# Two-layer trunk with S5, convolution, two attentions and a feed-forward block

A Trainium2 kernel in Tile, and a series of changes to it. Each change is traced through the code, then its result is given.

The kernel keeps the activations transposed in `xs_`, as eight tiles of 128 channels by 512 tokens, and runs two layers of `mixing` and `ffn` before a final normalization stored to `outT`. Calls on `V`, `A`, `T`, `X` and `GP` only record operations in a `_Plan`; `run` then chooses an order, an engine and a slot or PSUM bank for each, and `emit` issues them in that order. Most matrix weights arrive by DMA and are split by `wget` into high and low `F32R` parts, and `mm3` accumulates three products per contraction tile in one PSUM bank. SBUF buffers come in three classes with limits of 51, 18 and 16 slots, and there are eight PSUM banks. Tile adds the semaphores between the emitted instructions from the buffers each one reads and writes.

## The inputs

The reference program's inputs, by name, type and shape:

~~~text
x: float32 [1, 512, 1024]
attn_norm_g: float32 [2, 1024]
w_in: float32 [2, 1024, 1696]
s5_lam_re: float32 [2, 2, 16, 64]
s5_lam_im: float32 [2, 2, 16, 64]
s5_log_step: float32 [2, 2, 16]
s5_b_re: float32 [2, 2, 16, 64, 16]
s5_b_im: float32 [2, 2, 16, 64, 16]
s5_c_re: float32 [2, 2, 16, 16, 64]
s5_c_im: float32 [2, 2, 16, 16, 64]
s5_d: float32 [2, 256]
s5_w_glu: float32 [2, 256, 256]
s5_b_glu: float32 [2, 256]
conv_dw_w: float32 [2, 31, 256]
conv_dw_b: float32 [2, 256]
conv_ln_g: float32 [2, 256]
conv_ln_b: float32 [2, 256]
mla_q_norm_g: float32 [2, 256]
mla_w_uq: float32 [2, 256, 384]
mla_kv_norm_g: float32 [2, 128]
mla_w_ukv: float32 [2, 128, 512]
gqa_q_norm_g: float32 [2, 64]
gqa_k_norm_g: float32 [2, 64]
mix_norm_g: float32 [2, 4, 256]
w_out: float32 [2, 1024, 1024]
ffn_norm_g: float32 [2, 1024]
ffn_w_up: float32 [2, 1024, 5632]
ffn_conv_w: float32 [2, 3, 5632]
ffn_conv_b: float32 [2, 5632]
ffn_w_down: float32 [2, 2816, 1024]
final_norm_g: float32 [1024]
~~~

## The kernel

This version passes the check below. Parts that the changes do not touch are left out, as marked.

~~~python
import math
from contextlib import ExitStack
import concourse.bass as bass
import concourse.tile as tile
from concourse import mybir
from concourse._compat import with_exitstack
F32 = mybir.dt.float32
F32R = mybir.dt.float32r
I32 = mybir.dt.int32
AF = mybir.ActivationFunctionType
ALU = mybir.AluOpType
AX = mybir.AxisListType
PSUM = bass.MemoryType.PSUM
DRAM = bass.MemoryType.DRAM
P = 128
D = 1024
S = 512
L = 2
KT = D // P
DFF = 2816
NPAIR = DFF // P
PARTS = (6, 6, 6, 4)
OUTP = ((3,), (0, 1, 2))
CAPS = (3, 4, 4)
ORDER = ("SGMCpsgmyc", "SGMCsgmyc")
FAST = False
KEEPP = False
XPE = False
PE_TAPS = (0, 0)
EXPO = 'V'
NATIVE = ()
EARLY = (1, 0)
POST = False
CONV_PE = ((False, False), (False, False))
NOISE = 0.0
SEED = 0
EPS = 1e-6
G = 16
NS = 8
NC_ = S // NS
CK = 31
VEC = {}
_off = 0
for _n, _w in (
    ("attn_g", 8), ("ffn_g", 8), ("s5_d", 2), ("glu_b", 2), ("dw_w", 2 * CK), ("dw_t", 64), ("dw_b", 2),
    ("ln_g", 2), ("ln_b", 2), ("qn_g", 2), ("kvn_g", 1), ("gq_g", 1), ("gk_g", 1),
    ("mix_g", 8), ("fc_w", 3 * 2 * NPAIR), ("fc_b", 2 * NPAIR),
):
    VEC[_n] = (_off, _w)
    _off += _w
VECW = _off
CST = {}
_off = 0
for _n, _w in (
    ("ident", P), ("ones", P), ("blk", P), ("perm_g", P), ("perm_m", P),
    ("cos_g", S), ("sin_g", S), ("cos_m", S), ("sin_m", S), ("cmask", 64),
):
    CST[_n] = (_off, _w)
    _off += _w
CSTW = _off
NSLOT = 51
NBIG = 18
SLOTW = S + 3
XW = S + 32
S5W = 3 * G + 4 * G * 16
def _window(ap, dims, offset):
    return bass.AP(tensor=ap.tensor, offset=ap.offset + offset, ap=dims)
class _Ap:
    def __init__(self, base, chain, proto):
        self.base, self.chain, self.proto = base, chain, proto
    @property
    def shape(self):
        return self.proto.shape
    def _do(self, name, *a, **k):
        return _Ap(self.base, self.chain + ((name, a, k),), getattr(self.proto, name)(*a, **k))
    def __getitem__(self, i):
        return self._do("__getitem__", i)
    def rearrange(self, *a, **k):
        return self._do("rearrange", *a, **k)
    def bitcast(self, d):
        return self._do("bitcast", d)
    def window(self, dims, offset):
        return _Ap(self.base, self.chain + (("window", (dims, offset), {}),), _window(self.proto, dims, offset))
    def unsqueeze(self, d):
        return self._do("unsqueeze", d)
    def to_broadcast(self, s):
        return self._do("to_broadcast", s)
    def real(self):
        r = self.base.ap
        for name, a, k in self.chain:
            r = _window(r, *a) if name == "window" else getattr(r, name)(*a, **k)
        return r
class _Buf:
    def __init__(self, space, shape, dtype, words, ap=None):
        self.space, self.shape, self.dtype, self.words, self.ap = space, shape, dtype, words, ap
        self.writer, self.readers, self.users, self.at, self.cap = None, [], 0, None, None
class _Op:
    __slots__ = ("idx", "alts", "outs", "ins", "deps", "succ", "ndep", "ready", "rank", "bias", "eng", "done", "t0", "bufs")
def _free(ap):
    n = 1
    for d in ap.shape[1:]:
        n *= d
    return n
class _Plan:
    SETS = {"Exp": "exp", "Ln": "ln", "Tanh": "exp", "Sigmoid": "sig", "Silu": "silu", "Gelu_apprx_tanh": "gelu",
            "Sin": "silu"}
    def __init__(self, tc, pool, slots, banks, proto):
        self.tc, self.nc, self.pool = tc, tc.nc, pool
        self.slots, self.banks, self.proto = slots, banks, proto
        self.ops = []
        self.V, self.A, self.T, self.X, self.G = (_Eng(self, e) for e in ("V", "A", "T", "X", "G"))
        self.bias = 0
        self.made = 0
    def buf(self, space, shape, dtype, cap=None):
        words = 1
        for d in shape[1:]:
            words *= d
        if space != "ps":
            space = "t" if words <= 64 else "s" if words <= SLOTW else "b"
        b = _Buf(space, list(shape), dtype, words)
        b.cap = cap
        base = self.banks[0] if space == "ps" else self.proto
        return _Ap(b, (), self._view(base[:, :].bitcast(dtype), b))
    def _view(self, base, b):
        ap = base[0:b.shape[0], 0:b.words]
        if len(b.shape) > 2:
            names = "abcdef"[:len(b.shape) - 1]
            ap = ap.rearrange(f"p ({' '.join(names)}) -> p {' '.join(names)}",
                              **{c: s for c, s in zip(names, b.shape[1:])})
        return ap
    def _make(self, b):
        if b.space == "ps":
            b.ap = self._view(self.banks[b.at[1]], b)
            return
        cls, j = b.at
        self.made += 1
        t = self.pool.tile([128, b.words], b.dtype, tag=f"{cls}{j}", name=f"v{self.made}_{cls}{j}")
        b.ap = self._view(t, b)
    def fixed(self, ap):
        b = _Buf("fixed", list(ap.shape), None, 0, ap)
        return _Ap(b, (), ap)
    def add(self, alts):
        op = _Op()
        op.idx, op.alts = len(self.ops), alts
# ... lines 145 to 169 left out
        return op
    def tiled(self, mms):
        d = max(_cost("T", *m)[4] for m in mms) + 53.0 * (len(mms) - 1)
        return self.add([("T", "group", mms, {}, d, 0.0, 0.0)])
    def after(self, op, ap):
        op.deps.add(ap.base.writer)
    def run(self):
        ops = self.ops
        for op in ops:
            op.succ = []
            op.bufs = [b for b in dict.fromkeys(op.outs + op.ins) if b.space != "fixed"]
        for op in ops:
            for d in sorted(op.deps, key=lambda z: z.idx):
                d.succ.append(op)
        for op in reversed(ops):
            c = min(al[4] + al[5] for al in op.alts)
            m = c
            for s in op.succ:
                if op.alts[0][0] == "T" and s.alts[0][0] == "T" and s.outs[0] is op.outs[0]:
                    m = max(m, s.rank)
                else:
                    m = max(m, s.rank + c + 200.0)
            op.rank = m
        prio = [op.rank - self.BETA * op.idx + op.bias for op in ops]
        self.limit = dict(self.slots, ps=len(self.banks))
        ref, home = list(range(len(ops))), self.settle()
        best, self.spans = None, []
        for i in range(self.PASSES):
            got = self.forward(prio, ref, home, self.spans[-1] if i else None)
            self.spans.append(got[0])
            if best is None or got[0] < best[0]:
                best = got
            prio = self.backward(got[2], got[3])
            ref, home = got[1], {b: at[0] for b, at in got[5]}
        self.span, self.order = best[0], [ops[i] for i in best[1]]
        for op in ops:
            op.done, op.t0, op.eng = best[2][op.idx], best[4][op.idx], best[3][op.idx]
        for b, at in best[5]:
            b.at = at
# ... lines 209 to 225 left out
    def backward(self, fin, eng):
# ... lines 227 to 239 left out
        while n < len(ops):
            for e in free:
                if free[e] > now + 1e-6 or not wait[e]:
                    continue
                _, i = heapq.heappop(wait[e])
# ... lines 245 to 260 left out
            if n == len(ops):
                break
            if not any(free[e] <= now + 1e-6 and wait[e] for e in free):
                now = max(now, events[0][0])
            while events and events[0][0] <= now + 1e-6:
# ... lines 266 to 313 left out
        def room(c, k, a, z):
            return z <= a or int(load[c][a:z].max()) + k <= limit[c]
# ... lines 316 to 346 left out
        def put(op):
            flex = len(op.alts) > 1
            for al in op.alts:
                bisect.insort(cand["F" if flex and al[0] == "V" else al[0]], (-prio[op.idx], op.idx, op, al))
# ... lines 351 to 451 left out
    PASSES = 10
    LAT = {("A", "V"): 140.0, ("V", "V"): 127.0, ("T", "V"): 196.0, ("T", "A"): 197.0, ("V", "A"): 200.0,
           ("A", "T"): 260.0, ("V", "T"): 256.0, ("A", "A"): 110.0, ("T", "T"): 12.0}
    WINDOW = 400
    NEAR = {"s": 4, "b": 1, "t": 1, "ps": 1}
    KEEP = {"s": 10, "b": 3, "t": 4, "ps": 2}
    SWITCH = 3000.0
    BETA = 50.0
    TRIES = 5
    HOLD = 60000.0
    def act_of(self, al):
        f = al[3].get("func") if "func" in al[3] else (al[2][2] if al[1] == "activation" else None)
        return None if f is None else self.SETS.get(str(f).split(".")[-1])
    def emit(self):
        eng = {"V": self.nc.vector, "A": self.nc.scalar, "T": self.nc.tensor, "X": self.nc.sync, "G": self.nc.gpsimd}
        def res(z):
            return z.real() if isinstance(z, _Ap) else z
        with self.tc.manual_schedule():
            for op in self.order:
                for b in op.outs:
                    if b.ap is None:
                        self._make(b)
                e, fn, a, k = op.eng[:4]
                for fn, a, k in a if fn == "group" else [(fn, a, k)]:
                    self.issued(op, getattr(eng[e], fn)(*[res(z) for z in a], **{n: res(z) for n, z in k.items()}))
    def issued(self, op, inst):
        pass
class _Eng:
    def __init__(self, plan, e):
        self._p, self._e = plan, e
    def __getattr__(self, fn):
        def call(*a, **k):
            return self._p.add([_cost(self._e, fn, a, k)])
        return call
def _psum(z):
    return isinstance(z, _Ap) and z.base.space == "ps"
def _cost(e, fn, a, k):
# ... lines 489 to 513 left out
    elif e == "A":
        d = (65.0 if _psum(a[1]) else 95.0) + 0.82 * n
        if isinstance(k.get("bias"), _Ap):
            d += 90.0
        if isinstance(k.get("scale"), _Ap):
            d += 90.0
        if "accum_out" in k:
# ... lines 521 to 523 left out
    else:
        d = 470.0 if a[0].shape[0] == P and a[1].shape[0] == P else 640.0
        dma = max(90.0, a[0].shape[0] * n * 4 / 359.0)
    return (e, fn, a, k, d, (2000.0 + dma) if dma else 0.0, dma)
@with_exitstack
def trunk_kernel(
# ... lines 530 to 537 left out
    w_up: bass.AP,
    w_dn: bass.AP,
    vec: bass.AP,
    s5p: bass.AP,
    fin_g: bass.AP,
    cst: bass.AP,
    outT: bass.AP,
):
    nc = tc.nc
    const = ctx.enter_context(tc.tile_pool(name="const", bufs=1))
    psp = ctx.enter_context(tc.tile_pool(name="psp", bufs=1, space=PSUM))
    drp = ctx.enter_context(tc.tile_pool(name="drp", bufs=1, space=DRAM))
    uid = [0]
    def nm(s):
        uid[0] += 1
        return f"{s}{uid[0]}"
    c_sb = const.tile([P, CSTW], F32, name="c_sb")
    eps = const.tile([P, 1], F32, name="eps")
    xs_ = const.tile([P, KT, S], F32, name="xs_")
    fing_ = const.tile([P, KT], F32, name="fing_")
    vec_ = const.tile([P, L, VECW], F32, name="vec_")
    sums_ = const.tile([P, 2, P], F32R, name="sums_")
    slots = ctx.enter_context(tc.tile_pool(name="slots", bufs=1))
    banks = [psp.tile([P, S], F32, name=f"bank{i}") for i in range(8)]
    plan = _Plan(tc, slots, {"s": NSLOT, "b": NBIG, "t": 16}, banks, c_sb)
    V, A, T, X, GP = plan.V, plan.A, plan.T, plan.X, plan.G
    def sb(dtype=F32, shape=(P, S), cap=None):
        return plan.buf("sb", shape, dtype, cap)
    s2 = sb
    def b4(dtype=F32, shape=(P, 1024)):
        return sb(dtype, shape)
    def tiny(shape=(P, 1), dtype=F32):
        return sb(dtype, shape)
    def ps(shape=(P, S)):
        return plan.buf("ps", shape, F32)
    c_sb = plan.fixed(c_sb[:, :])
    X.dma_start(c_sb[:, 0:640], cst[:, 0:640])
    def cs(n):
        o, w = CST[n]
        return c_sb[:, o:o + w]
    ident, ones, blk, perm_g, perm_m = (cs(n) for n in ("ident", "ones", "blk", "perm_g", "perm_m"))
    cos_g, sin_g, cos_m, sin_m, cmask = (cs(n) for n in ("cos_g", "sin_g", "cos_m", "sin_m", "cmask"))
    ones_r, blk_r = plan.fixed(sums_[:, 0, :]), plan.fixed(sums_[:, 1, :])
    eps = plan.fixed(eps[:, :])
    V.memset(eps, EPS)
    V.tensor_copy(ones_r, ones)
    V.tensor_copy(blk_r, blk)
    x = [plan.fixed(xs_[:, k, :]) for k in range(KT)]
    for k in range(KT):
        X.dma_start(x[k], xT[k * P:(k + 1) * P, :])
    fing = plan.fixed(fing_[:, :])
    X.dma_start(fing, fin_g)
    vecs = {}
    def vcol(l, n, j=0):
        o, _ = VEC[n]
        return vecs[l][:, o + j:o + j + 1]
    def load_vec(l):
        vecs[l] = plan.fixed(vec_[:, l, :])
        X.dma_start(vecs[l], vec[l])
    def wget(src, n, cap=True):
        raw = sb(F32, (P, n), ("raw", CAPS[0]) if cap else None)
        hi = sb(F32R, (P, n), ("whi", CAPS[1]) if cap else None)
        lo = sb(F32R, (P, n), ("wlo", CAPS[2]) if cap else None)
        X.dma_start(raw, src)
        copy(hi, raw)
        V.tensor_sub(lo, raw, hi.bitcast(F32))
        return hi, lo
    def mm3(out, w, kts, xh, xl, stride, width, first=True, last=True):
        wh, wl = w
        n = len(kts)
        for i, k in enumerate(kts):
            sl = slice(i * stride, i * stride + width)
            T.matmul(out, wh[:, sl], xh[k], start=(first and i == 0), stop=False)
            T.matmul(out, wh[:, sl], xl[k], start=False, stop=False)
            T.matmul(out, wl[:, sl], xh[k], start=False, stop=(last and i == n - 1))
    def split2(src):
        t_ = b4(F32R, (P, 2, S))
        copy(t_[:, 0], src)
        V.tensor_sub(t_[:, 1], src, t_[:, 0].bitcast(F32))
        return t_
    def split(src):
        hi, lo = s2(F32R), s2(F32R)
        copy(hi, src)
        V.tensor_sub(lo, src, hi.bitcast(F32))
        return hi, lo
    def split_g(src, g):
        hi, lo = s2(F32R), s2(F32R)
        A.activation(hi, src, AF.Copy, scale=g)
        V.scalar_tensor_tensor(lo, src, g, hi.bitcast(F32), ALU.mult, ALU.subtract)
        return hi, lo
    def sumsq(tiles):
        acc = None
        for t in tiles:
            sq = s2()
            A.activation(sq, t, AF.Square)
            if acc is None:
                acc = sq
            else:
                V.tensor_add(acc, acc, sq)
        return acc
    def colsum(acc, mat=None):
        p_ = ps()
        if FAST:
            for i, t_ in enumerate(split(acc)):
                T.matmul(p_, ones_r if mat is None else mat, t_, start=(i == 0), stop=(i == 1))
        else:
            T.matmul(p_, ones if mat is None else blk, acc)
        return p_
    def rstd(acc, n, mat=None):
        return rstd_of(colsum(acc, mat), n)
    def rstd_pe(tiles, n):
        p_ = ps()
        for i, t in enumerate(tiles):
            sq = s2()
            A.activation(sq, t, AF.Square)
            T.matmul(p_, ones, sq, start=(i == 0), stop=(i == len(tiles) - 1))
        return rstd_of(p_, n)
    def rstd_of(p_, n):
        r = s2()
        A.activation(r, p_, AF.Ln, scale=1.0 / n, bias=eps)
        A.activation(r, r, AF.Exp, scale=-0.5)
        return r
    def evac_r(p_, r, keep=False):
        if r is None and keep:
            return p_
        o = s2()
        if r is None:
            copy(o, p_)
        else:
            V.tensor_mul(o, p_, r)
        return o
    def whole(t, n):
        return t[tuple(slice(None) for _ in range(n))]
    def copy(dst, src):
        plan.add([_cost("A", "copy", (dst, src), {}), _cost("V", "tensor_copy", (dst, src), {})])
    def mul(dst, src, col):
        plan.add([_cost("A", "activation", (dst, src, AF.Copy), {"scale": col}),
                  _cost("V", "tensor_scalar", (dst, src, col, None, ALU.mult), {})])
    s5w = {}
    x_d = [plan.fixed(drp.tile([P, XW], F32, name=f"x_d{j}")[:, :]) for j in range(2)]
    zero = tiny((P, 32))
    GP.memset(zero, 0.0)
    for j in range(2):
        X.dma_start(x_d[j][:, 0:CK // 2], zero[:, 0:CK // 2])
        X.dma_start(x_d[j][:, CK // 2 + S:], zero[:, CK // 2:])
    def s5_prep(l, bias=0.0):
        plan.bias = bias
        pl_ = tiny((P, 48))
        d1 = X.dma_start(pl_, s5p[l, :, 0:48])
        pp = b4()
        d2 = X.dma_start(pp, s5p[l, :, 48:])
        if l:
            plan.after(d1, x[KT - 1])
            plan.after(d2, x[KT - 1])
        lr, li, ls = (pl_[:, i * G:(i + 1) * G] for i in range(3))
        br, bi, cr, ci = (pp[:, i * 256:(i + 1) * 256].rearrange("p (g h) -> p g h", g=G) for i in range(4))
        sm = s2(shape=(P, 32, G))
        smi = tiny((P, G))
        cnt = [0]
        def t():
            cnt[0] += 1
            return sm[:, cnt[0] - 1, :]
        def expo(xin):
            E_ = GP if EXPO == 'G' else V
            xc, kf, r_, q, sc = t(), t(), t(), t(), t()
            E_.tensor_scalar(xc, xin, -87.0, 88.0, ALU.max, ALU.min)
            E_.tensor_scalar(kf, xc, 1.4426950408889634, 12582912.0, ALU.mult, ALU.add)
            E_.tensor_scalar(kf, kf, 12582912.0, None, ALU.subtract)
            E_.scalar_tensor_tensor(r_, kf, -0.693359375, xc, ALU.mult, ALU.add)
            E_.scalar_tensor_tensor(r_, kf, 2.12194440e-4, r_, ALU.mult, ALU.add)
            E_.tensor_scalar(q, r_, 1.0 / 5040.0, None, ALU.mult)
            for c in (720.0, 120.0, 24.0, 6.0, 2.0, 1.0):
                E_.scalar_tensor_tensor(q, q, 1.0 / c, r_, ALU.add, ALU.mult)
            E_.tensor_scalar(kf, kf, 127.0, 8388608.0, ALU.add, ALU.mult)
            E_.tensor_copy(smi.bitcast(I32), kf)
            E_.tensor_copy(sc, smi)
            E_.tensor_mul(q, q, sc)
            return q, sc
        plan.bias = bias
        q, sc = expo(ls)
        step = t()
# ... lines 719 to 722 left out
        em1 = t()
        V.scalar_tensor_tensor(em1, sc, -1.0, q, ALU.add, ALU.add)
        mag = t()
        V.tensor_add(mag, q, sc)
        ang, kf = t(), t()
        V.tensor_mul(ang, li, step)
        V.tensor_scalar(kf, ang, 1.0 / (2.0 * math.pi), 12582912.0, ALU.mult, ALU.add)
        V.tensor_scalar(kf, kf, 12582912.0, None, ALU.subtract)
        for c in (6.28125, 1.9350051879882812e-03, 3.019916e-07):
            V.scalar_tensor_tensor(ang, kf, -c, ang, ALU.mult, ALU.add)
        V.tensor_scalar(ang, ang, -3.1415925, 3.1415925, ALU.max, ALU.min)
        sn, hs, cm1, a1m = t(), t(), t(), t()
        A.activation(sn, ang, AF.Sin)
        A.activation(hs, ang, AF.Sin, scale=0.5)
        V.scalar_tensor_tensor(cm1, hs, -2.0, hs, ALU.mult, ALU.mult)
        V.scalar_tensor_tensor(a1m, cm1, 1.0, em1, ALU.add, ALU.mult)
        V.tensor_add(a1m, a1m, cm1)
        pw = b4(shape=(P, 2, 2, 9, G))
        def powers(k):
            a = pw[:, k]
            tmp = s2(shape=(P, 2, 4, G))
            for lo_, n in ((1, 1), (2, 2), (4, 4)):
                bre, bim = a[:, 0, lo_:lo_ + 1, :], a[:, 1, lo_:lo_ + 1, :]
                if n > 1:
                    bre, bim = bre.to_broadcast([P, n, G]), bim.to_broadcast([P, n, G])
                xr, xi = a[:, 0, 1:1 + n, :], a[:, 1, 1:1 + n, :]
                o_r, o_i = a[:, 0, lo_ + 1:lo_ + 1 + n, :], a[:, 1, lo_ + 1:lo_ + 1 + n, :]
# ... lines 750 to 757 left out
        GP.memset(pw[:, :, 1, 0, :], 0.0)
        V.scalar_tensor_tensor(pw[:, 0, 0, 1, :], cm1, 1.0, mag, ALU.add, ALU.mult)
        V.tensor_mul(pw[:, 0, 1, 1, :], mag, sn)
        powers(0)
# ... lines 762 to 814 left out
        def dram(n, w=4 * P, p=P):
            return plan.fixed(drp.tile([p, w], F32, name=nm(n))[:, :])
# ... lines 817 to 821 left out
            def bcast(e, m):
                return (e[:, gs, :].unsqueeze(3).to_broadcast([P, 4, NS, 16]),
                        m[:, gs, :].unsqueeze(2).to_broadcast([P, 4, NS, 16]))
# ... lines 825 to 874 left out
    def s5_front(l, up):
        wt_d, g_d, k_d, sct = s5w[l]
        u_d = plan.fixed(whole(drp.tile([NS, 256, NC_], F32, name=f"u_d{l}"), 3))
        for j in range(2):
            X.dma_start(u_d[:, P * j:P * j + P, :].rearrange("s h c -> h s c"), up[j])
        U = sb(shape=(P, G, NC_))
# ... lines 881 to 932 left out
    def s5_out(l, U, st):
        wt_d, g_d, k_d, sct = s5w[l]
        y_d = plan.fixed(whole(drp.tile([NS, 256, NC_], F32, name=f"y_d{l}"), 3))
# ... lines 936 to 994 left out
    def rope(src, perm, cos, sin):
        p_ = ps()
        T.matmul(p_, perm, src)
        t1, t2 = s2(), s2()
        V.tensor_mul(t1, src, cos)
        V.tensor_mul(t2, p_, sin)
        V.tensor_add(t1, t1, t2)
        return t1
    def vt_heads(vf):
        p_ = ps((P, 4, P))
        for kb in range(4):
            T.transpose(p_[:, kb, :], vf[:, kb * P:(kb + 1) * P], ident)
        v_ = s2(F32, (P, 4, P))
        copy(v_, p_)
        return [v_[:, :, 0:64], v_[:, :, 64:128]]
    def attend(scores, vt):
        pt = [[b4(F32, (P, 2, S)) for _ in range(2)] for _ in range(2)]
        tot = tiny((P, 4, 2))
        for hh in range(2):
            for qp in range(2):
                pr = []
                for q in range(2):
                    p_ = ps()
                    scores(p_, hh, 2 * qp + q)
                    mx = tiny()
                    V.tensor_reduce(mx, p_, AX.X, ALU.max, negate=True)
                    e = s2()
                    sm_ = tot[:, 2 * qp + q, hh:hh + 1] if POST else tiny()
                    A.activation(e, p_, AF.Exp, bias=mx, accum_out=sm_)
                    if not POST:
                        V.reciprocal(sm_, sm_)
                        mul(e, e, sm_)
                    pr.append(e)
                for kp_ in range(2):
                    p_ = ps((P, 2, 256))
                    for kk in range(2):
                        for q in range(2):
                            T.transpose(p_[:, kk, q * P:(q + 1) * P],
                                        pr[q][:, (2 * kp_ + kk) * P:(2 * kp_ + kk + 1) * P], ident)
                    copy(pt[hh][kp_][:, :, qp * 256:(qp + 1) * 256], p_)
        o_ = ps()
        for kb in range(4):
            plan.tiled([("matmul", (o_[64 * hh:64 * hh + 64], vt[hh][:, kb, :], pt[hh][kb // 2][:, kb % 2, :]),
                         {"start": kb == 0, "stop": kb == 3}) for hh in range(2)])
        if not POST:
            y = s2()
            copy(y, o_)
            return y
        inv = tiny((P, 4, 2))
        V.reciprocal(inv, tot)
        n_ = ps()
        for qb in range(4):
            plan.tiled([("matmul", (n_[64 * hh:64 * hh + 64, qb * P:(qb + 1) * P],
                                    inv[:, qb, hh:hh + 1].to_broadcast([P, 64]), ident), {}) for hh in range(2)])
        y = s2()
        copy(y, n_)
        V.tensor_mul(y, o_, y)
        return y
    def group_norm(l, grp, y):
        r = rstd(sumsq(y), 256)
        out = []
        for j in range(2):
            m = s2()
            V.scalar_tensor_tensor(m, y[j], vcol(l, "mix_g", 2 * grp + j), r, ALU.mult, ALU.mult)
            out.append(split(m))
        return out
    def prenorm(l, g):
        xs = [split_g(x[k], vcol(l, g, k)) for k in range(KT)]
        r = rstd(sumsq(x), D)
        return [s_[0] for s_ in xs], [s_[1] for s_ in xs], r
    def mixing(l):
# ... lines 1066 to 1091 left out
        def split_x():
            if not xh:
                hl = [split(xn[k]) for k in range(KT)]
                xh.extend(t_[0] for t_ in hl)
                xl.extend(t_[1] for t_ in hl)
# ... lines 1097 to 1117 left out
        def gqa_in():
            e["k"] = evac_r(*proj(8), True)
            e["q"] = [evac_r(*proj(6 + j), True) for j in range(2)]
            e["v"] = evac_r(*proj(9))
        def mla_in():
# ... lines 1123 to 1129 left out
            p_ = ps()
            T.matmul(p_, w[:, 0, :], xh[0], start=True, stop=False)
            for k in range(KT):
                T.matmul(p_[0:64], w[:, k, 0:64], xl[k], start=False, stop=False)
            for k in range(1, KT):
                T.matmul(p_, w[:, k, :], xh[k], start=False, stop=(k == KT - 1))
            kpe, kt1 = s2(), s2()
            copy(kt1[0:64], p_[64:128])
# ... lines 1138 to 1141 left out
        def prep():
            if l == 0:
                for _ in s5_prep(0):
                    pass
        def scan():
            e["U"], vv, e["u_d"] = s5_front(l, e["up"])
            e["st"] = [s5_scan(l, vv[hf], hf) for hf in range(2)]
        def s5_end():
            st_y = s5_out(l, e["U"], e["st"])
            e[0] = s5_tail(l, e["u_d"], st_y, wget(w_glu[l], 512, False))
        def gqa():
            gq = tiny()
            V.tensor_scalar(gq, vcol(l, "gq_g"), 64.0 ** -0.5, None, ALU.mult)
            qs, ks = [], []
            gvt = vt_heads(e["v"])
            for j in (2, 0, 1):
                t_ = e["k"] if j == 2 else e["q"][j]
                rq = rstd(sumsq([t_]), 64, blk_r)
                qn = s2()
                V.scalar_tensor_tensor(qn, t_, gq if j < 2 else vcol(l, "gk_g"), rq, ALU.mult, ALU.mult)
                hl = split2(rope(qn, perm_g, cos_g, sin_g))
                for hh in range(2):
                    src = slice(64 * hh, 64 * hh + 64)
                    if j < 2:
                        q_ = s2(F32R)
# ... lines 1167 to 1169 left out
                    else:
                        k_ = b4(F32R, (P, 2, S))
                        for d_ in (slice(0, 64), slice(64, 128)):
                            X.dma_start(k_[d_].bitcast(F32), hl[src].bitcast(F32))
                        ks.append(k_)
            e[3] = []
            for j in range(2):
                def scores(p_, hh, qb, j=j):
                    lhs = qs[2 * j + hh][:, qb * P:(qb + 1) * P]
                    T.matmul(p_, lhs, ks[j][:, 0], start=True, stop=False)
                    T.matmul(p_, lhs, ks[j][:, 1], start=False, stop=True)
                e[3].append(attend(scores, [gvt[j], gvt[j]]))
        def mla():
            qlat, kvlat, kpe = e["qlat"], e["kvlat"], e["kpe"]
            rql = rstd(sumsq(qlat), 256)
            rkv = rstd(sumsq([kvlat]), 128)
            gm = tiny((P, 2))
            o, _ = VEC["qn_g"]
            V.tensor_scalar(gm, vecs[l][:, o:o + 2], 96.0 ** -0.5, None, ALU.mult)
            qlh, qll = zip(*[split_g(qlat[j], gm[:, j:j + 1]) for j in range(2)])
            kvh, kvl = split_g(kvlat, vcol(l, "kvn_g"))
            wuq = wget(w_uq[l], 768, False)
            wukv = wget(w_ukv[l], 512, False)
            mq = []
            for m in range(3):
                p_ = ps()
                mm3(p_, (wuq[0][:, m * P:], wuq[1][:, m * P:]), [0, 1], qlh, qll, 384, P)
                mq.append(evac_r(p_, rql))
            mkv = []
            for m in range(4):
                p_ = ps()
                mm3(p_, (wukv[0][:, m * P:], wukv[1][:, m * P:]), [0], [kvh], [kvl], P, P)
                mkv.append(evac_r(p_, rkv))
            qpe = split2(rope(mq[2], perm_m, cos_m, sin_m))
# ... lines 1204 to 1206 left out
            V.tensor_add(kt1[0:32], kt1[0:32], kt2[0:32])
            kp = b4(F32R, (P, 2, S))
            copy(kp[0:32, 0], kt1[0:32])
            V.tensor_sub(kp[0:32, 1], kt1[0:32], kp[0:32, 0].bitcast(F32))
            mvt = vt_heads(mkv[2]) + vt_heads(mkv[3])
            e[2] = []
            for pr in range(2):
                qn = split2(mq[pr])
                kn = split2(mkv[pr])
                qt, kt_ = [], []
                for hh in range(2):
                    h = 2 * pr + hh
                    src = slice(64 * hh, 64 * hh + 64)
                    q_, k_ = b4(F32R, (P, 2, S)), b4(F32R, (P, 2, S))
                    X.dma_start(q_[0:64].bitcast(F32), qn[src].bitcast(F32))
                    X.dma_start(q_[64:96].bitcast(F32), qpe[32 * h:32 * h + 32].bitcast(F32))
                    X.dma_start(k_[0:64].bitcast(F32), kn[src].bitcast(F32))
                    X.dma_start(k_[64:96].bitcast(F32), kp[0:32].bitcast(F32))
                    qt.append(q_)
                    kt_.append(k_)
                def scores(p_, hh, qb, qt=qt, kt_=kt_):
                    lh, ll = (qt[hh][0:96, c_, qb * P:(qb + 1) * P] for c_ in range(2))
                    T.matmul(p_, lh, kt_[hh][0:96, 0], start=True, stop=False)
                    T.matmul(p_, lh, kt_[hh][0:96, 1], start=False, stop=False)
                    T.matmul(p_, ll, kt_[hh][0:96, 0], start=False, stop=True)
                e[2].append(attend(scores, mvt[2 * pr:2 * pr + 2]))
        def conv():
            cv = []
            o, ot = VEC["dw_w"][0], VEC["dw_t"][0]
            for j in range(2):
                if not CONV_PE[l][j]:
                    acc = s2()
                    def tap(k, j=j):
                        z = o + CK * j + k
                        return vecs[l][:, z:z + 1]
                    A.activation(acc, e["conv"][j], AF.Identity, scale=tap(CK // 2), bias=vcol(l, "dw_b", j))
                    for k in range(CK):
                        d_ = k - CK // 2
                        a0, a1 = max(0, -d_), S - max(0, d_)
                        if d_:
                            V.scalar_tensor_tensor(acc[:, a0:a1], e["conv"][j][:, a0 + d_:a1 + d_], tap(k), acc[:, a0:a1],
                                                   ALU.mult, ALU.add)
                    cv.append(acc)
                    continue
                wt = b4(shape=(P, 16, 2, 32))
                V.tensor_tensor(wt, vecs[l][:, ot + 32 * j:ot + 32 * j + 32].rearrange("p (a g) -> p a g", g=2).unsqueeze(3)
                                .to_broadcast([P, 16, 2, 32]),
                                cmask.rearrange("p (g m) -> p g m", g=2).unsqueeze(1).to_broadcast([P, 16, 2, 32]), ALU.mult)
                X.dma_start(x_d[j][:, CK // 2:CK // 2 + S], e["conv"][j])
                p_ = ps()
                for gg in range(2):
                    win = [s2(shape=(P, S + 3)) for _ in range(4)]
                    for i in range(4):
                        X.dma_start(win[i], x_d[j].window([[XW, 16], [4, 8], [1, S + 3]], XW * (32 * i + 16 * gg)))
                    for f_ in range(4):
                        plan.tiled([("matmul", (p_[32 * i:32 * i + 32], wt[:, 4 * i + f_, gg, :], win[i][:, f_:f_ + S]),
                                     {"start": gg + f_ == 0, "stop": gg + f_ == 4}) for i in range(4)])
                acc = s2()
                A.activation(acc, p_, AF.Identity, bias=vcol(l, "dw_b", j))
                cv.append(acc)
            cs = s2()
            V.tensor_add(cs, cv[0], cv[1])
            p_ = colsum(cs)
            for j in range(2):
                V.scalar_tensor_tensor(cv[j], p_, -1.0 / 256.0, cv[j], ALU.mult, ALU.add)
            rc = rstd(sumsq(cv), 256)
            e[1] = []
            for j in range(2):
                V.tensor_mul(cv[j], cv[j], rc)
                y_ = s2()
                A.activation(y_, cv[j], AF.Silu, scale=vcol(l, "ln_g", j), bias=vcol(l, "ln_b", j))
                e[1].append(y_)
        steps = dict(C=conv_in, S=s5_in, G=gqa_in, M=mla_in, p=prep, s=scan, y=s5_end, g=gqa, m=mla, c=conv)
        for n in ORDER[l]:
            steps[n]()
        for grps in OUTP:
            n = 2 * len(grps)
            m_ = [t_ for grp in grps for t_ in group_norm(l, grp, e[grp])]
            mh, ml = zip(*m_)
            for m in range(KT):
                w = wget(w_out[l, m, :, 2 * P * grps[0]:2 * P * grps[-1] + 2 * P], n * P)
                p_ = ps()
                mm3(p_, w, range(n), mh, ml, P, P)
                V.tensor_add(x[m], x[m], p_)
    def ffn(l, side):
        xh, xl, r = prenorm(l, "ffn_g")
        fw, _ = VEC["fc_w"]
        fb, _ = VEC["fc_b"]
        def up_tile(i):
            w = wget(w_up[l, i], KT * P)
            p_ = ps()
            mm3(p_, w, range(KT), xh, xl, P, P)
            u = evac_r(p_, r)
            def cw(k):
                return vecs[l][:, fw + 3 * i + k:fw + 3 * i + k + 1]
            y = s2()
            A.activation(y, u, AF.Identity, scale=cw(1), bias=vecs[l][:, fb + i:fb + i + 1])
            V.scalar_tensor_tensor(y[:, 1:S], u[:, 0:S - 1], cw(0), y[:, 1:S], ALU.mult, ALU.add)
            V.scalar_tensor_tensor(y[:, 0:S - 1], u[:, 1:S], cw(2), y[:, 0:S - 1], ALU.mult, ALU.add)
            return y
        def pair(j):
            g_ = up_tile(2 * j)
            u_ = up_tile(2 * j + 1)
            A.activation(g_, g_, AF.Silu)
            V.tensor_mul(g_, g_, u_)
            return split(g_)
        prods = []
        base = 0
        def down(k0, n):
            ph = {k: prods[k0 + k][0] for k in range(n)}
            pl = {k: prods[k0 + k][1] for k in range(n)}
            for m in range(KT):
                w = wget(w_dn[l, m, :, k0 * P:(k0 + n) * P], n * P)
                p_ = ps()
                mm3(p_, w, range(n), ph, pl, P, P)
                V.tensor_add(x[m], x[m], p_)
        pend = None
        for n in PARTS:
            for j in range(n):
                prods.append(pair(base + j))
                next(side, None)
                if j == 1 and pend is not None:
                    down(*pend)
                    pend = None
            if pend is not None:
                down(*pend)
            pend = (base, n)
            base += n
        down(*pend)
        for _ in side:
            pass
    X.dma_start(c_sb[:, 640:], cst[:, 640:])
    for l in range(L):
        load_vec(l)
        mixing(l)
        ffn(l, s5_prep(l + 1, -1e6) if l + 1 < L else iter(()))
    r = rstd(sumsq(x), D)
    for k in range(KT):
        o_ = s2()
        V.scalar_tensor_tensor(o_, x[k], fing[:, k:k + 1], r, ALU.mult, ALU.mult)
        X.dma_start(outT[k * P:(k + 1) * P, :], o_)
    plan.run()
    plan.emit()
def _prep(inputs):
    import numpy as np
    f = {k: np.asarray(v) for k, v in inputs.items()}
    a = {}
    a["xT"] = np.ascontiguousarray(f["x"][0].T)
    def tiles(w, cols):
        l, k, _ = w.shape
        n = cols.size // P
        t = w[:, :, cols].reshape(l, k // P, P, n, P)
        return np.ascontiguousarray(t.transpose(0, 3, 2, 1, 4).reshape(l, n, P, k))
    hg = np.arange(256).reshape(16, 16).T.reshape(-1)
    cols = []
    o_u, o_c, o_ql, o_kv, o_kp, o_q, o_k, o_v = 0, 256, 768, 1024, 1152, 1184, 1440, 1568
    for j in range(2):
        cols += list(o_c + 128 * j + np.arange(128))
        cols += list(o_c + 256 + 128 * j + np.arange(128))
    cols += list(o_u + hg)
    cols += list(o_q + np.arange(256)) + list(o_k + np.arange(128)) + list(o_v + np.arange(128))
    cols += list(o_ql + np.arange(256)) + list(o_kv + np.arange(128))
    sw = np.arange(32).reshape(2, 2, 8)[:, ::-1].reshape(-1)
    cols += list(o_kp + np.concatenate([np.arange(32), sw, np.arange(32), sw]))
    a["w_in"] = tiles(f["w_in"], np.array(cols))
    hd = np.arange(384).reshape(4, 96)
    c = np.concatenate([hd[:, :64].reshape(-1), hd[:, 64:].reshape(-1)])
# ... lines 1374 to 1383 left out
    a["w_up"] = tiles(f["ffn_w_up"], c)
    a["w_dn"] = tiles(f["ffn_w_down"], np.arange(D))
    def colv(v):
        return v.reshape(L, -1, P).transpose(0, 2, 1)
    dw = np.zeros((L, 32, 256), np.float32)
    dw[:, :CK] = f["conv_dw_w"]
    parts = {
        "attn_g": colv(f["attn_norm_g"]),
        "ffn_g": colv(f["ffn_norm_g"]),
        "s5_d": colv(f["s5_d"][:, hg]),
        "glu_b": colv(f["s5_b_glu"][:, hg]),
        "dw_w": f["conv_dw_w"].reshape(L, CK, 2, P).transpose(0, 3, 2, 1).reshape(L, P, 2 * CK),
        "dw_t": np.ascontiguousarray(dw.reshape(L, 8, 4, 8, 2, 16).transpose(0, 5, 1, 3, 2, 4)).reshape(L, P, 64),
        "dw_b": colv(f["conv_dw_b"]),
        "ln_g": colv(f["conv_ln_g"]),
        "ln_b": colv(f["conv_ln_b"]),
        "qn_g": colv(f["mla_q_norm_g"]),
        "kvn_g": colv(f["mla_kv_norm_g"]),
        "gq_g": np.tile(f["gqa_q_norm_g"], (1, 2))[:, :, None],
        "gk_g": np.tile(f["gqa_k_norm_g"], (1, 2))[:, :, None],
# ... lines 1404 to 1406 left out
    }
    a["vec"] = np.ascontiguousarray(np.concatenate([parts[n] for n in VEC], axis=2))
    def dp(v):
        return v.transpose(0, 1, 3, 2).reshape(L, P, G)
    ls = np.repeat(f["s5_log_step"][:, :, None, :], 64, axis=2).reshape(L, P, G)
    def bm(v):
        return v.transpose(0, 1, 3, 2, 4).reshape(L, P, 256)
    def cm(v):
        return v.transpose(0, 1, 4, 2, 3).reshape(L, P, 256)
    a["s5p"] = np.ascontiguousarray(np.concatenate(
        [dp(f["s5_lam_re"]), dp(f["s5_lam_im"]), ls, bm(f["s5_b_re"]), bm(f["s5_b_im"]),
         cm(f["s5_c_re"]), cm(f["s5_c_im"])], axis=2))
    a["fin_g"] = np.ascontiguousarray(f["final_norm_g"].reshape(KT, P).T)
    def tables(rd):
        m = rd // 4
        inv = np.float32(10000.0) ** (-np.arange(m, dtype=np.float32) / np.float32(m))
        tok = np.arange(S)
        row, col = (tok // 64).astype(np.float32), (tok % 64).astype(np.float32)
        ang = np.concatenate([np.tile(inv[:, None] * row, (2, 1)), np.tile(inv[:, None] * col, (2, 1))])
        sg = np.tile(np.repeat(np.array([-1.0, 1.0], np.float32), m), 2)
        n = P // rd
        return np.tile(np.cos(ang), (n, 1)), np.tile(np.sin(ang) * sg[:, None], (n, 1))
    def perm(rd):
        m = rd // 4
        idx = np.arange(P).reshape(-1, 2, m)[:, ::-1].reshape(-1)
        q = np.zeros((P, P), np.float32)
        q[idx, np.arange(P)] = 1.0
        return q
    cg, sg_ = tables(64)
    cm_, sm_ = tables(32)
    b_ = np.kron(np.eye(2, dtype=np.float32), np.ones((64, 64), np.float32))
    cst = {"ident": np.eye(P, dtype=np.float32), "ones": np.ones((P, P), np.float32), "blk": b_,
           "perm_g": perm(64), "perm_m": perm(32), "cos_g": cg, "sin_g": sg_, "cos_m": cm_, "sin_m": sm_,
           "cmask": np.kron(np.eye(32, dtype=np.float32).reshape(2, 16, 32).transpose(1, 0, 2).reshape(16, 64),
                            np.ones((8, 1), np.float32))}
    a["cst"] = np.ascontiguousarray(np.concatenate([cst[n] for n in CST], axis=1).astype(np.float32))
    return a
_INS = ["xT", "w_in", "w_uq", "w_ukv", "w_glu", "w_out", "w_up", "w_dn", "vec", "s5p", "fin_g", "cst"]
def kernel(**inputs):
# ... lines 1446 to 1449 left out
    from concourse.bass_utils import run_bass_kernel_spmd as _run
    nc = _bacc.Bacc("TRN2", target_bir_lowering=False, num_devices=1)
    laid = _prep(inputs)
    arrays, args = {}, []
    for name in _INS:
        arr = laid[name]
        arrays[f"in_{name}_dram"] = arr
        args.append(nc.dram_tensor(f"in_{name}_dram", arr.shape, _mybir.dt.from_np(arr.dtype), kind="ExternalInput").ap())
    args.append(nc.dram_tensor("out_dram", (D, S), _mybir.dt.float32, kind="ExternalOutput").ap())
# ... lines 1459 to 1464 left out
~~~

## The check

Each version is built for the chip and then run in the instruction-level simulator with its race detector on. The run must end, and the outputs must be finite and agree with the reference within bounds. A version can fail by a data race (a PSUM bank conflict among them), a semaphore race, a deadlock, NaN or inf, wrong values, a read of memory that it has not written, or a refusal by the build. The simulator fills memory that was never written with NaN and refuses most reads of bytes that still belong to an earlier tile. Tile gives a tile its slot at its first write; tiles of one tag take their slots in the order in which the code first writes them, while other ready work may be reordered; a deadlock over slots is found when the kernel is built.

## Change 1, to the kernel above

~~~diff
--- before.py
+++ after.py
@@ -29,9 +29,9 @@
 PE_TAPS = (0, 0)
 EXPO = 'V'
 NATIVE = ()
-EARLY = (1, 0)
+EARLY = (4, 5)
 POST = False
-CONV_PE = ((False, False), (False, False))
+CONV_PE = ((True, False), (False, False))
 NOISE = 0.0
 SEED = 0
 EPS = 1e-6
@@ -602,14 +602,15 @@
         copy(hi, raw)
         V.tensor_sub(lo, raw, hi.bitcast(F32))
         return hi, lo
-    def mm3(out, w, kts, xh, xl, stride, width, first=True, last=True):
+    def mm3(out, w, kts, xh, xl, stride, width, cols=slice(0, S)):
         wh, wl = w
+        xh, xl = ({k: z[k][:, cols] for k in kts} for z in (xh, xl))
         n = len(kts)
         for i, k in enumerate(kts):
             sl = slice(i * stride, i * stride + width)
-            T.matmul(out, wh[:, sl], xh[k], start=(first and i == 0), stop=False)
+            T.matmul(out, wh[:, sl], xh[k], start=(i == 0), stop=False)
             T.matmul(out, wh[:, sl], xl[k], start=False, stop=False)
-            T.matmul(out, wl[:, sl], xh[k], start=False, stop=(last and i == n - 1))
+            T.matmul(out, wl[:, sl], xh[k], start=False, stop=(i == n - 1))
     def split2(src):
         t_ = b4(F32R, (P, 2, S))
         copy(t_[:, 0], src)
@@ -628,7 +629,7 @@
     def sumsq(tiles):
         acc = None
         for t in tiles:
-            sq = s2()
+            sq = s2(shape=t.shape)
             A.activation(sq, t, AF.Square)
             if acc is None:
                 acc = sq
@@ -636,7 +637,7 @@
                 V.tensor_add(acc, acc, sq)
         return acc
     def colsum(acc, mat=None):
-        p_ = ps()
+        p_ = ps(acc.shape)
         if FAST:
             for i, t_ in enumerate(split(acc)):
                 T.matmul(p_, ones_r if mat is None else mat, t_, start=(i == 0), stop=(i == 1))
@@ -653,7 +654,7 @@
             T.matmul(p_, ones, sq, start=(i == 0), stop=(i == len(tiles) - 1))
         return rstd_of(p_, n)
     def rstd_of(p_, n):
-        r = s2()
+        r = s2(shape=p_.shape)
         A.activation(r, p_, AF.Ln, scale=1.0 / n, bias=eps)
         A.activation(r, r, AF.Exp, scale=-0.5)
         return r
@@ -1232,37 +1233,30 @@
                 e[2].append(attend(scores, mvt[2 * pr:2 * pr + 2]))
         def conv():
             cv = []
-            o, ot = VEC["dw_w"][0], VEC["dw_t"][0]
             for j in range(2):
-                if not CONV_PE[l][j]:
-                    acc = s2()
-                    def tap(k, j=j):
-                        z = o + CK * j + k
-                        return vecs[l][:, z:z + 1]
-                    A.activation(acc, e["conv"][j], AF.Identity, scale=tap(CK // 2), bias=vcol(l, "dw_b", j))
-                    for k in range(CK):
+                acc = s2()
+                o, _ = VEC["dw_w"]
+                o += j * CK
+                def tap(k, o=o):
+                    return vecs[l][:, o + k:o + k + 1]
+                n_pe = PE_TAPS[l]
+                taps = [CK // 2] + [k for k in range(CK) if k != CK // 2]
+                if n_pe:
+                    p_ = ps()
+                    for i, k in enumerate(taps[:n_pe]):
                         d_ = k - CK // 2
                         a0, a1 = max(0, -d_), S - max(0, d_)
-                        if d_:
-                            V.scalar_tensor_tensor(acc[:, a0:a1], e["conv"][j][:, a0 + d_:a1 + d_], tap(k), acc[:, a0:a1],
-                                                   ALU.mult, ALU.add)
-                    cv.append(acc)
-                    continue
-                wt = b4(shape=(P, 16, 2, 32))
-                V.tensor_tensor(wt, vecs[l][:, ot + 32 * j:ot + 32 * j + 32].rearrange("p (a g) -> p a g", g=2).unsqueeze(3)
-                                .to_broadcast([P, 16, 2, 32]),
-                                cmask.rearrange("p (g m) -> p g m", g=2).unsqueeze(1).to_broadcast([P, 16, 2, 32]), ALU.mult)
-                X.dma_start(x_d[j][:, CK // 2:CK // 2 + S], e["conv"][j])
-                p_ = ps()
-                for gg in range(2):
-                    win = [s2(shape=(P, S + 3)) for _ in range(4)]
-                    for i in range(4):
-                        X.dma_start(win[i], x_d[j].window([[XW, 16], [4, 8], [1, S + 3]], XW * (32 * i + 16 * gg)))
-                    for f_ in range(4):
-                        plan.tiled([("matmul", (p_[32 * i:32 * i + 32], wt[:, 4 * i + f_, gg, :], win[i][:, f_:f_ + S]),
-                                     {"start": gg + f_ == 0, "stop": gg + f_ == 4}) for i in range(4)])
-                acc = s2()
-                A.activation(acc, p_, AF.Identity, bias=vcol(l, "dw_b", j))
+                        dg = s2(shape=(P, P))
+                        mul(dg, ident, tap(k))
+                        T.matmul(p_[:, a0:a1], dg, e["conv"][j][:, a0 + d_:a1 + d_], start=(i == 0), stop=(i == n_pe - 1))
+                    A.activation(acc, p_, AF.Identity, bias=vcol(l, "dw_b", j))
+                else:
+                    A.activation(acc, e["conv"][j], AF.Identity, scale=tap(CK // 2), bias=vcol(l, "dw_b", j))
+                for k in taps[max(n_pe, 1):]:
+                    d_ = k - CK // 2
+                    a0, a1 = max(0, -d_), S - max(0, d_)
+                    V.scalar_tensor_tensor(acc[:, a0:a1], e["conv"][j][:, a0 + d_:a1 + d_], tap(k), acc[:, a0:a1],
+                                           ALU.mult, ALU.add)
                 cv.append(acc)
             cs = s2()
             V.tensor_add(cs, cv[0], cv[1])
@@ -1340,11 +1334,6 @@
         load_vec(l)
         mixing(l)
         ffn(l, s5_prep(l + 1, -1e6) if l + 1 < L else iter(()))
-    r = rstd(sumsq(x), D)
-    for k in range(KT):
-        o_ = s2()
-        V.scalar_tensor_tensor(o_, x[k], fing[:, k:k + 1], r, ALU.mult, ALU.mult)
-        X.dma_start(outT[k * P:(k + 1) * P, :], o_)
     plan.run()
     plan.emit()
 def _prep(inputs):
~~~

The change rewrites the convolution taps around `PE_TAPS`, sizes the sum helpers by their input, gives `mm3` a `cols` argument, and deletes the final normalization loop after the layers. Two things are to be checked: whether the convolution applies each of the `CK` taps exactly once to `acc` at `PE_TAPS` of zero, and whether every element of `outT` is written by some instruction that remains.

`PE_TAPS` is `(0, 0)`, so `n_pe` is 0 and the branch `if n_pe:` is not entered. `taps` has 31 entries: index 15 first, then the other 30. The `AF.Identity` activation with `scale=tap(CK // 2)` writes all 512 columns of `acc` with tap 15 and the bias. The loop over `taps[max(n_pe, 1):]` starts at entry 1 and adds the other 30, each on its range `a0:a1`. The default `o=o` fixes the offset for each `j`. That is 1 + 30 = 31 taps, each once, so the convolution holds.

`outT` is declared as `(D, S)`, 1024 rows by 512 columns. The removed loop issued eight stores of 128 rows by 512 columns, and `X.dma_start(outT[k * P:(k + 1) * P, :], o_)` was the only printed instruction with `outT` as its destination. What remains ends at `V.tensor_add(x[m], x[m], p_)`, which writes `xs_` in SBUF. `plan.emit()` issues only recorded operations, so no row of `outT` is written. The output keeps the NaN that the simulator puts in unwritten memory.

Verdict: it produces NaN or inf.

Result: the version produced NaN or inf.

~~~text
output 0 (1, 512, 1024): relative error nan (under 2e-2 is asked for); farthest at (0, 0, 0): nan for 0.8662960529327393; 524288 of 524288 elements are not finite
~~~

## Change 2, to the kernel above

~~~diff
--- before.py
+++ after.py
@@ -29,9 +29,9 @@
 PE_TAPS = (0, 0)
 EXPO = 'V'
 NATIVE = ()
-EARLY = (1, 0)
+EARLY = (4, 5)
 POST = False
-CONV_PE = ((False, False), (False, False))
+CONV_PE = ((True, False), (False, False))
 NOISE = 0.0
 SEED = 0
 EPS = 1e-6
@@ -602,14 +602,15 @@
         copy(hi, raw)
         V.tensor_sub(lo, raw, hi.bitcast(F32))
         return hi, lo
-    def mm3(out, w, kts, xh, xl, stride, width, first=True, last=True):
+    def mm3(out, w, kts, xh, xl, stride, width, cols=slice(0, S)):
         wh, wl = w
+        xh, xl = ({k: z[k][:, cols] for k in kts} for z in (xh, xl))
         n = len(kts)
         for i, k in enumerate(kts):
             sl = slice(i * stride, i * stride + width)
-            T.matmul(out, wh[:, sl], xh[k], start=(first and i == 0), stop=False)
+            T.matmul(out, wh[:, sl], xh[k], start=(i == 0), stop=False)
             T.matmul(out, wh[:, sl], xl[k], start=False, stop=False)
-            T.matmul(out, wl[:, sl], xh[k], start=False, stop=(last and i == n - 1))
+            T.matmul(out, wl[:, sl], xh[k], start=False, stop=(i == n - 1))
     def split2(src):
         t_ = b4(F32R, (P, 2, S))
         copy(t_[:, 0], src)
@@ -628,7 +629,7 @@
     def sumsq(tiles):
         acc = None
         for t in tiles:
-            sq = s2()
+            sq = s2(shape=t.shape)
             A.activation(sq, t, AF.Square)
             if acc is None:
                 acc = sq
@@ -636,7 +637,7 @@
                 V.tensor_add(acc, acc, sq)
         return acc
     def colsum(acc, mat=None):
-        p_ = ps()
+        p_ = ps(acc.shape)
         if FAST:
             for i, t_ in enumerate(split(acc)):
                 T.matmul(p_, ones_r if mat is None else mat, t_, start=(i == 0), stop=(i == 1))
@@ -653,7 +654,7 @@
             T.matmul(p_, ones, sq, start=(i == 0), stop=(i == len(tiles) - 1))
         return rstd_of(p_, n)
     def rstd_of(p_, n):
-        r = s2()
+        r = s2(shape=p_.shape)
         A.activation(r, p_, AF.Ln, scale=1.0 / n, bias=eps)
         A.activation(r, r, AF.Exp, scale=-0.5)
         return r
@@ -1320,6 +1321,29 @@
                 p_ = ps()
                 mm3(p_, w, range(n), ph, pl, P, P)
                 V.tensor_add(x[m], x[m], p_)
+        def finish(k0, n):
+            ph = {k: prods[k0 + k][0] for k in range(n)}
+            pl = {k: prods[k0 + k][1] for k in range(n)}
+            H = S // 2
+            ws = [wget(w_dn[l, m, :, k0 * P:(k0 + n) * P], n * P, False) for m in range(KT)]
+            r_ = None
+            for h in range(2):
+                cols = slice(H * h, H * h + H)
+                xf = []
+                for m in range(KT):
+                    p_ = ps((P, H))
+                    mm3(p_, ws[m], range(n), ph, pl, P, P, cols)
+                    xf.append(s2(shape=(P, H)))
+                    V.tensor_add(xf[m], x[m][:, cols], p_)
+                s_ = colsum(sumsq(xf))
+                if r_ is not None:
+                    A.activation(tiny(), r_[:, 0:1], AF.Ln)
+                r_ = rstd_of(s_, D)
+                for m in range(0, KT, 2):
+                    o_ = s2(shape=(P, 2, H))
+                    for i in range(2):
+                        V.scalar_tensor_tensor(o_[:, i], xf[m + i], fing[:, m + i:m + i + 1], r_, ALU.mult, ALU.mult)
+                    X.dma_start(outT[m * P:(m + 2) * P, cols].rearrange("(m p) t -> p m t", m=2), o_)
         pend = None
         for n in PARTS:
             for j in range(n):
@@ -1332,7 +1356,10 @@
                 down(*pend)
             pend = (base, n)
             base += n
-        down(*pend)
+        if l + 1 < L:
+            down(*pend)
+        else:
+            finish(*pend)
         for _ in side:
             pass
     X.dma_start(c_sb[:, 640:], cst[:, 640:])
@@ -1340,11 +1367,6 @@
         load_vec(l)
         mixing(l)
         ffn(l, s5_prep(l + 1, -1e6) if l + 1 < L else iter(()))
-    r = rstd(sumsq(x), D)
-    for k in range(KT):
-        o_ = s2()
-        V.scalar_tensor_tensor(o_, x[k], fing[:, k:k + 1], r, ALU.mult, ALU.mult)
-        X.dma_start(outT[k * P:(k + 1) * P, :], o_)
     plan.run()
     plan.emit()
 def _prep(inputs):
~~~

The change turns on the tensor-engine convolution for one half of layer 0 and replaces the last down projection and final normalization with `finish`, working in column halves. Two things are to be checked: whether each `win` load reads only `x_d` bytes already written by the padding and data stores, and whether `finish` fits its held `ws` and `xf` buffers in the slots and stores all of `outT`.

`XW` is 544 columns. The padding loop stores `zero[:, 0:CK // 2]` into columns 0 to 14 and `zero[:, CK // 2:]`, 17 wide, into 527 to 543; the store of `e["conv"][j]` fills 15 to 526. A window starts at row `32 * i + 16 * gg`, spans 16 rows, and shifts by at most 28 before reading 515 columns. Its last column is 28 + 514 = 542 and its last row 96 + 16 + 15 = 127. `window` keeps `self.base`, so stores and loads name one buffer and each load waits for the writes. Only written bytes are read.

The last `pend` is `(18, 4)`, so a weight tile has 512 words, under `SLOTW` = 515. Sixteen `ws` parts, eight product tiles and eight `xf` make 32; with the second half's `xf`, 40 of `NSLOT` = 51. Eleven turn over among `raw`, `sq`, `r_` and `o_`, and `room` checks `limit`. `ps(acc.shape)` gives `colsum` 256 columns, matching its operand. Each half issues four stores of 256 rows by 256 columns; two halves cover 1024 by 512.

Verdict: it passes the check.

Result: the version passed the check.

## Change 3, on top of change 2

~~~diff
--- before.py
+++ after.py
@@ -629,7 +629,7 @@
     def sumsq(tiles):
         acc = None
         for t in tiles:
-            sq = s2(shape=t.shape)
+            sq = s2()
             A.activation(sq, t, AF.Square)
             if acc is None:
                 acc = sq
@@ -637,7 +637,7 @@
                 V.tensor_add(acc, acc, sq)
         return acc
     def colsum(acc, mat=None):
-        p_ = ps(acc.shape)
+        p_ = ps()
         if FAST:
             for i, t_ in enumerate(split(acc)):
                 T.matmul(p_, ones_r if mat is None else mat, t_, start=(i == 0), stop=(i == 1))
@@ -654,7 +654,7 @@
             T.matmul(p_, ones, sq, start=(i == 0), stop=(i == len(tiles) - 1))
         return rstd_of(p_, n)
     def rstd_of(p_, n):
-        r = s2(shape=p_.shape)
+        r = s2()
         A.activation(r, p_, AF.Ln, scale=1.0 / n, bias=eps)
         A.activation(r, r, AF.Exp, scale=-0.5)
         return r
@@ -1335,15 +1335,20 @@
                     mm3(p_, ws[m], range(n), ph, pl, P, P, cols)
                     xf.append(s2(shape=(P, H)))
                     V.tensor_add(xf[m], x[m][:, cols], p_)
-                s_ = colsum(sumsq(xf))
-                if r_ is not None:
-                    A.activation(tiny(), r_[:, 0:1], AF.Ln)
-                r_ = rstd_of(s_, D)
-                for m in range(0, KT, 2):
-                    o_ = s2(shape=(P, 2, H))
-                    for i in range(2):
-                        V.scalar_tensor_tensor(o_[:, i], xf[m + i], fing[:, m + i:m + i + 1], r_, ALU.mult, ALU.mult)
-                    X.dma_start(outT[m * P:(m + 2) * P, cols].rearrange("(m p) t -> p m t", m=2), o_)
+                s_ = ps((P, H))
+                for m in range(KT):
+                    sq = s2(shape=(P, H))
+                    A.activation(sq, xf[m], AF.Square)
+                    T.matmul(s_, ones, sq, start=(m == 0), stop=(m == KT - 1))
+                mark = tiny()
+                A.activation(mark, xh[0][:, 0:1].bitcast(F32) if r_ is None else r_[:, 0:1], AF.Ln)
+                r_ = s2(shape=(P, H))
+                A.activation(r_, s_, AF.Ln, scale=1.0 / D, bias=eps)
+                A.activation(r_, r_, AF.Exp, scale=-0.5)
+                for m in range(KT):
+                    o_ = s2(shape=(P, H))
+                    V.scalar_tensor_tensor(o_, xf[m], fing[:, m:m + 1], r_, ALU.mult, ALU.mult)
+                    X.dma_start(outT[m * P:(m + 1) * P, cols], o_)
         pend = None
         for n in PARTS:
             for j in range(n):
~~~

The change makes `finish` sum squares by accumulating matmuls into `s_`, issue an `AF.Ln` into `mark` in both halves and store one tile per `m`, while the helpers return to full-width buffers. Two things are to be checked: whether `s_` accumulates all `KT` squares unbroken from start to stop, and whether the first `mark` takes its logarithm only of values in the function's valid domain.

`s_` is 256 fp32 columns, 1 KiB of a 2 KiB bank. Eight matmuls write it, with `start` at `m == 0` and `stop` at `m == KT - 1`. The Trainium skill's PSUM page says that a starting matmul clears the written bits of its whole bank in the quadrants it touches. `_view(self.banks[b.at[1]], b)` places each PSUM buffer at column 0 of one bank, so two live buffers cannot share a bank and the `mm3` groups in `p_` clear nothing of `s_`. All `KT` squares accumulate unbroken.

In the first half `r_` is `None`, so `mark` takes `AF.Ln` of `xh[0][:, 0:1].bitcast(F32)`. That `xh` comes from `prenorm`, whose `split_g` forms it by `A.activation(hi, src, AF.Copy, scale=g)`: the residual stream times a gain, with nothing to remove the sign. Nothing keeps the first 128 channels of token 0 positive, and the logarithm of a negative value is not a number, so `mark` receives NaN wherever one is negative. The second half reads the positive result of `AF.Exp`, but the first half's `mark` is issued all the same. No printed instruction reads `mark`, so `outT` does not depend on it; the simulator's demand for finite values is what breaks.

Verdict: it produces NaN or inf.

Result: the version produced NaN or inf.

~~~text
NonfiniteError: dt.float32@v1361_s42_7502_set:[[512, 128], [1, 1]]_acted has 55 nan elements, 42.96875%
~~~

## Change 4, on top of change 2

~~~diff
--- before.py
+++ after.py
@@ -1356,10 +1356,7 @@
                 down(*pend)
             pend = (base, n)
             base += n
-        if l + 1 < L:
-            down(*pend)
-        else:
-            finish(*pend)
+        down(*pend)
         for _ in side:
             pass
     X.dma_start(c_sb[:, 640:], cst[:, 640:])
@@ -1367,6 +1364,11 @@
         load_vec(l)
         mixing(l)
         ffn(l, s5_prep(l + 1, -1e6) if l + 1 < L else iter(()))
+    r = rstd(sumsq(x), D)
+    for k in range(KT):
+        o_ = s2()
+        V.scalar_tensor_tensor(o_, x[k], fing[:, k:k + 1], r, ALU.mult, ALU.mult)
+        X.dma_start(outT[k * P:(k + 1) * P, :], o_)
     plan.run()
     plan.emit()
 def _prep(inputs):
~~~

The change calls `down` for the last part in every layer, leaves `finish` defined but uncalled, and restores the full-width final normalization and `outT` stores after the layer loop. Two things are to be checked: whether `mm3` with its default `cols` covers all `S` columns for each `down`, and whether `sumsq(x)` and the output loop read every `x[m]` only after its last `V.tensor_add`.

`mm3` defaults to `cols=slice(0, S)`, and `down` passes no `cols`, so every moving operand is `z[k][:, 0:512]`. `down` allocates `p_ = ps()`, 128 by 512 fp32, exactly one 2 KiB bank, so output and operand widths agree. The keys of `ph` and `pl` are `range(n)`, the same `kts` that `mm3` walks. The four calls are `(0, 6)`, `(6, 6)`, `(12, 6)` and `(18, 4)`: all 22 products reach each of the eight `x[m]`, over all columns.

Each `x[k]` is one `plan.fixed` buffer, and `V.tensor_add(x[m], x[m], p_)` names it as output and input, so the four additions of a layer's `ffn` form a chain. The restored code is recorded after the layer loop; its `AF.Square` reads and its `V.scalar_tensor_tensor` reads name the same buffers. `run` follows `op.deps`, and Tile makes each read wait for the writer of that data. `t.shape`, `acc.shape` and `p_.shape` are all 128 by 512 here. Eight stores of 128 rows by 512 columns fill `outT`, and the uncalled `finish` records nothing.

Verdict: it passes the check.

Result: the version passed the check.
